# A change to a kernel

A Trainium2 kernel in Tile for eight cores. Each change is traced through the code before it is run; then its result is given, and at the end why.

## The inputs

From the reference program:

~~~python
D_MODEL = 2048
BATCH = 1
SEQ = 256
DEPTH = 2
GRID_W = 64
CTX_LEN = 256
HEAD_DIM = 128
GDN_HEADS = 8
NA_HEADS = 8
GDN_WIDTH = GDN_HEADS * HEAD_DIM
NA_WIDTH = NA_HEADS * HEAD_DIM
GDN_CONV = 5
GDN_CHUNK = 64
NA_KH = 8
NA_KW = 16
SC_CONV = 3
FFN_HIDDEN = -(-8 * D_MODEL // (3 * 256)) * 256
ROPE_THETA = 10000.0
NORM_EPS = 1e-6
EVEN_SEGS = (GDN_WIDTH, GDN_WIDTH, NA_WIDTH, NA_WIDTH, 2 * GDN_HEADS, 2 * GDN_HEADS, GDN_WIDTH, NA_WIDTH, GDN_WIDTH)
N_CTX_SEGS = 6
kernel_name = 'hybrid_gdn_natten_shortconv_dit'
_drawn_inputs = setup_float32
def setup_float32(seed: int = 0) -> dict:
    key = jax.random.key(0)
    ks = iter(jax.random.split(key, 32))
    n_even, n_odd = (DEPTH + 1) // 2, DEPTH // 2
    f32 = jnp.float32
    d = D_MODEL
    def normal(shape, scale):
        return jax.random.normal(next(ks), shape, f32) * scale
    def gain(shape):
        return 1.0 + normal(shape, 0.02)
    dt = jnp.exp(jax.random.uniform(next(ks), (n_even, 2, GDN_HEADS), f32,
                                    minval=math.log(1e-3), maxval=math.log(1e-1)))
    a_log = jnp.log(jax.random.uniform(next(ks), (n_even, 2, GDN_HEADS), f32, minval=1.0, maxval=16.0))
    mix_w = GDN_WIDTH + NA_WIDTH
    return {
        'x': normal((BATCH, SEQ, d), 1.0),
        'c': normal((BATCH, d), 1.0),
        'ctx': normal((BATCH, CTX_LEN, d), 1.0),
        'c_ctx': normal((d,), 1.0),
        'ada_w': normal((DEPTH, d, 6 * d), 0.5 * d ** -0.5),
        'ada_b': normal((DEPTH, 6 * d), 0.02),
        'norm_mix': gain((DEPTH, d)),
        'norm_ffn': gain((DEPTH, d)),
        'ffn_w_gate': normal((DEPTH, d, FFN_HIDDEN), d ** -0.5),
        'ffn_w_up': normal((DEPTH, d, FFN_HIDDEN), d ** -0.5),
        'ffn_w_down': normal((DEPTH, FFN_HIDDEN, d), FFN_HIDDEN ** -0.5),
        'final_norm': gain((d,)),
        'ev_w_in': normal((n_even, d, sum(EVEN_SEGS)), d ** -0.5),
        'ev_conv': normal((n_even, GDN_CONV, 3 * GDN_WIDTH), GDN_CONV ** -0.5),
        'ev_a_log': a_log,
        'ev_dt_bias': dt + jnp.log(-jnp.expm1(-dt)),
        'ev_gdn_norm': gain((n_even, HEAD_DIM)),
        'ev_rpb': normal((n_even, NA_HEADS, 2 * NA_KH - 1, 2 * NA_KW - 1), 0.1),
        'ev_w_out': normal((n_even, mix_w, d), mix_w ** -0.5),
        'od_w_in': normal((n_odd, d, 3 * d), d ** -0.5),
        'od_conv': normal((n_odd, SC_CONV, d), SC_CONV ** -0.5),
        'od_w_out': normal((n_odd, d, d), d ** -0.5),
    }
def setup_float32(seed=0):
    import zlib
    import numpy as np
    out = dict(_drawn_inputs(seed))
    spreads = {}
    factors = {'norm_mix': 4.565,
     'norm_ffn': 7.271,
     'final_norm': 2.784,
     'ev_gdn_norm': 8.0,
     'ev_rpb': 8.0}
    for name, (base, spread) in spreads.items():
        noise = np.random.default_rng([zlib.crc32(name.encode()), seed]).standard_normal(out[name].shape)
        drawn = base * np.exp(spread * noise) if base else spread * noise
        out[name] = jnp.asarray(drawn.astype(out[name].dtype))
    for name, factor in factors.items():
        out[name] = (out[name] * factor).astype(out[name].dtype)
    return out
def setup_inputs():
    return {k: jnp.asarray(v).astype(jnp.bfloat16) for k, v in setup_float32(0).items()}
~~~

## The kernel

This version passes the check below. Parts that the changes do not touch are left out, as marked.

~~~python
import math
import numpy as np
import concourse.bass as bass
from concourse import mybir
bf = mybir.dt.bfloat16
f32 = mybir.dt.float32
i32 = mybir.dt.int32
AF = mybir.ActivationFunctionType
ALU = mybir.AluOpType
AX = mybir.AxisListType
ALL = ("core_a", "core_b", "hbm")
G8 = [list(range(8))]
P = 128
D = 2048
EPS = 1e-6
XP = 132
LOADS_IN_FLIGHT = 2
def input_shard_spec():
    return {
        "norm_mix": (None, ALL),
        "norm_ffn": (None, ALL),
        "final_norm": (ALL,),
# ... lines 23 to 32 left out
def _bf16(a):
    import ml_dtypes
    return np.ascontiguousarray(a).astype(ml_dtypes.bfloat16)
def _constants():
# ... lines 37 to 50 left out
    for ch in range(64):
# ... lines 52 to 57 left out
    c["na_mask"] = _bf16(np.tile(np.where(win[::-1], 0.0, -1e30).astype(np.float32), (2, 4)))
    return c
class Chains:
    def __init__(self, t):
        self.t, self.cs, self.done = t, [], {}
    def add(self, prio, gen):
        self.cs.append(dict(p=prio, g=gen, r=0.0, need=[]))
    def run(self):
        while self.cs:
# ... lines 67 to 80 left out
            except StopIteration:
                self.cs.remove(c)
                continue
            if isinstance(v, list):
                c["need"] = v
            elif isinstance(v, float):
                c["r"] = max(c["r"], v)
            else:
                self.t += v[0]
                c["r"] = self.t + v[1]
                for n in v[2:]:
                    self.done[n] = c["r"]
def kernel(tc, ins, outs):
    nc = tc.nc
    ins = {k: v[:] for k, v in ins.items()}
    V, S, T, GP, SP = nc.vector, nc.scalar, nc.tensor, nc.gpsimd, nc.sync
    sync_dep = mybir.DependencyInfo(mybir.DependencyClass.Sync, mybir.DependencyReason.DATA)
    order_dep = mybir.DependencyInfo(mybir.DependencyClass.NoSync, mybir.DependencyReason.SCHED_ONLY)
    def behind(a, b):
        tc.add_manual_dep(a.ins, b.ins.name, order_dep, reason="order")
# ... lines 101 to 103 left out
    with ExitStack() as es:
# ... lines 105 to 107 left out
        pt = pg_stack.enter_context(tc.sbuf_pool(name="pt", bufs=2))
# ... lines 109 to 112 left out
        after = []
        def load(o, i):
            ins_ = SP.dma_start(out=o, in_=i)
            k = depth[0]
            if len(loads) >= k:
                tc.add_manual_dep(ins_.ins, loads[-k].ins.name, sync_dep, reason="pace")
            while after:
                tc.add_manual_dep(ins_.ins, after.pop().ins.name, sync_dep, reason="pace")
            loads.append(ins_)
            return ins_
        def mm_ps(name="mm"):
            return pp.tile([P, 512], f32, name=name, tag="mm", bufs=3)
        def g_ps(name="g", dt=f32):
            return pp.tile([P, 512 if dt == f32 else 1024], dt, name=name, tag="gg", bufs=3)
        def l_ps(name="l", dt=f32):
            return pp.tile([P, 512 if dt == f32 else 1024], dt, name=name, tag="lv", bufs=2)
        NB = dict(G=11, F=8, D=6)
        SHP = dict(G=[P, 2048], F=[P, 4 * 704], D=[P, D])
        hist = {k: [] for k in NB}
        pend = []
        class Ld:
            def __init__(self, tag, name, src, n=None, rows=P, width=None):
                self.tag, self.name, self.src, self.n, self.rows, self.width = tag, name, src, n, rows, width
                self.t, self.ret = None, False
                pend.append(self)
            def emit(self):
                t = pw.tile(SHP[self.tag], bf, name=self.name, tag=self.tag, bufs=NB[self.tag])
# ... lines 140 to 153 left out
            def __init__(self, f):
                self.emit = f
                pend.append(self)
        class Hold:
            def __init__(self):
                pend.append(self)
        def pump():
            while pend:
                ld = pend[0]
                if isinstance(ld, Hold):
                    return
                if ld.tag:
                    h = hist[ld.tag]
                    if len(h) >= NB[ld.tag] and not h[len(h) - NB[ld.tag]].ret:
                        return
                pend.pop(0).emit()
        def release(hold, ins_):
            after.append(ins_)
            pend.remove(hold)
            pump()
        def retire(lds):
            for ld in lds:
                ld.ret = True
            pump()
        alog = pd.tile([P, 2], bf, name="alog")
        dtb = pd.tile([P, 2], bf, name="dtb")
        xin, cin = ins["x"][0], ins["ctx"][0]
        xtok = {}
        def load_tok(T_):
            src = (xin, cin)[T_ // 2]
            xtok[T_] = Ld("G", f"tok{T_}", src[(T_ % 2) * P:(T_ % 2) * P + P, :])
# ... lines 185 to 188 left out
        def load_ada(l, s):
            return [Ld("G", f"ada{l}{s}{h}", aw[l].rearrange("(k p) n -> p k n", p=P)[:, h * 8:h * 8 + 8, bass.ds(pid * 256 + s * D, 256)], n=256) for h in range(2)]
        def wk(lds, kt):
            return lds[kt // 8].t[:, kt % 8, :]
        def load_cols256(name, src):
            return [Ld("G", f"{name}{h}", src[:, h * 8:h * 8 + 8], n=256) for h in range(2)]
        def load_gate_up(l):
            return {(nm, h): Ld("F", f"{nm}{l}{h}", ins["ffn_w_" + nm][l].rearrange("(k p) n -> p k n", p=P)[:, h * 4:h * 4 + 4, :], n=704)
                    for h in range(4) for nm in ("gate", "up")}
        def load_down(l):
            return [Ld("D", f"down{l}{j}", ins["ffn_w_down"][l, j * P:j * P + (P if j < 5 else 64), :], rows=P if j < 5 else 64) for j in range(6)]
        vrow = pd.tile([P, P], bf, name="vrow")
# ... lines 201 to 206 left out
        vrow2 = pd.tile([P, P], bf, name="vrow2")
        GP.memset(vrow2[:], 0.0)
        def small_loads():
            cv = ins["ev_conv"].flatten().rearrange("(a n) -> a n", n=1024)[:, bass.ds(pid * 128, 128)]
            SP.dma_start(out=vrow2[6:21, :], in_=cv)
            SP.dma_start(out=alog[:], in_=ins["ev_a_log"].flatten().unsqueeze(0).to_broadcast([P, 2]))
            SP.dma_start(out=dtb[:], in_=ins["ev_dt_bias"].flatten().unsqueeze(0).to_broadcast([P, 2]))
            SP.dma_start(out=vrow2[0:4, :], in_=ins["norm_ffn"].rearrange("l (q p) -> (l q) p", p=P))
            SP.dma_start(out=vrow2[4:6, :], in_=ins["final_norm"].rearrange("(q p) -> q p", p=P))
            SP.dma_start(out=vrow2[21:27, :], in_=ins["od_conv"][0].rearrange("t (q p) -> (t q) p", p=P))
        ones_f = pc.tile([P, P], f32, name="ones_f")
        GP.memset(ones_f[:], 1.0)
        zer_f = pd.tile([P, P], f32, name="zer_f")
        GP.memset(zer_f[:], 0.0)
        tri = pc.tile([P, 3 * P], f32, name="tri")
        triU, triL, identf = tri[:, 0:P], tri[:, P:2 * P], tri[:, 2 * P:3 * P]
        GP.affine_select(out=identf, in_=ones_f[:], pattern=[[1, P]], compare_op=ALU.is_equal, fill=0.0, base=0, channel_multiplier=-1)
        ident = pc.tile([P, P], bf, name="ident")
        V.tensor_copy(out=ident[:], in_=identf)
        mhalf = pc.tile([P, 4], f32, name="mhalf")
# ... lines 227 to 229 left out
        flip = pd.tile([P, P], bf, name="flip")
        GP.affine_select(out=flip[:, 0:64], in_=ones_f[:, 0:64], pattern=[[1, 64]], compare_op=ALU.is_equal, fill=0.0, base=-63, channel_multiplier=1)
        GP.affine_select(out=flip[:, 64:P], in_=ones_f[:, 64:P], pattern=[[1, 64]], compare_op=ALU.is_equal, fill=0.0, base=64 - 191, channel_multiplier=1)
        negm = pd.tile([P, 2, P], f32, name="negm")
        for d in range(2):
            GP.affine_select(out=negm[:, d, :], in_=zer_f[:], pattern=[[1 - 2 * d, P]], compare_op=ALU.is_ge, fill=-1e30, base=-1, channel_multiplier=2 * d - 1)
        ones_b = pc.tile([P, 2], bf, name="ones_b")
# ... lines 237 to 247 left out
        wab_t = pd.tile([P, 16, 32], bf, name="wab")
        Fn(lambda: small_loads())
        SEG = dict(ka=0, va=1024, kb=2048, vb=3072, qa=4128, qb=5152, za=6176)
        wseg = {}
        def load_seg(sg):
            wseg[sg] = Ld("G", "w_" + sg, wi[:, :, bass.ds(pid * P + SEG[sg], P)], n=P)
        lev = pd.tile([P, 7, 256], bf, name="lev")
        rope = pd.tile([P, 640], bf, name="rope")
        cosb, sinb, rotm = rope[:, 0:256], rope[:, 256:512], rope[:, 512:640]
        gn = pd.tile([P, P], bf, name="gn")
        namask = pd.tile([P, 256], bf, name="namask")
        biasm = pd.tile([P, 2, 256], bf, name="biasm")
        xown = pd.tile([P, 2, 256], bf, name="xown")
        def na_bias():
            rpb = ins["ev_rpb"]
            for r in range(4):
                b0 = rpb.offset + (7 - r) * 31 + 15 - 63
                src = bass.AP(rpb.tensor, b0, [[1, 64], [31, 4], [1, 64]])
                SP.dma_start(out=biasm[(r % 2) * 64:(r % 2) * 64 + 64, r // 2, :].rearrange("p (j k) -> p j k", k=64), in_=src)
            SP.dma_start(out=namask[:], in_=cst["na_mask"])
            SP.dma_start(out=gn[:], in_=ins["ev_gdn_norm"][0].unsqueeze(0).to_broadcast([P, P]))
            GP.tensor_tensor(out=biasm[:], in0=biasm[:], in1=namask[:].unsqueeze(1).to_broadcast([P, 2, 256]), op=ALU.add)
        def consts():
            SP.dma_start(out=rope[:], in_=cst["rope_b"])
            SP.dma_start(out=lev[:], in_=cst["lev"].rearrange("p (a b) -> p a b", b=256))
        load_seg("ka")
        pend.insert(ka_at, pend.pop())
        Fn(lambda: depth.__setitem__(0, LOADS_IN_FLIGHT))
# ... lines 276 to 281 left out
        for sg in ("qa", "vb", "za"):
# ... lines 283 to 301 left out
        def rsqrt_pool(v, n, name, add):
            y = pt.tile([P, n], f32, name="rp_y_" + name)
            a = pt.tile([P, n], f32, name="rp_a_" + name)
            V.tensor_scalar(out=a[:], in0=v, scalar1=add, scalar2=None, op0=ALU.add)
            GP.tensor_tensor(out=y[:], in0=a[:], in1=mhalf[:, 0:n], op=ALU.pow)
            return y
        def rsqrt(v, name, mul, add, n=1):
            y = pt.tile([P, n], f32, name="rs_y_" + name)
            a = pt.tile([P, n], f32, name="rs_a_" + name)
            w = pt.tile([P, n], f32, name="rs_w_" + name)
# ... lines 312 to 322 left out
            return y
        def hk(h, kt, c0, c1):
            return h[:, kt // 2, (kt % 2) * XP + c0:(kt % 2) * XP + c1]
        wz = pd.tile([P, 512], bf, name="wz")
        V.memset(wz[:], 0.0)
        def warm(n, lhsT, rhs):
            wps = g_ps("warm")
            for _ in range(n):
                T.matmul(wps[:, 0:rhs.shape[-1]], lhsT=lhsT, rhs=rhs, start=True, stop=True)
        warm(14, wz[:, 0:P], wz[:])
        ps = g_ps("vt_ps", bf)
        T.transpose(ps[:, 0:P], vrow[:], ident[:])
        vt = pc.tile([P, 60], f32, name="vt")
        V.tensor_copy(out=vt[:], in_=ps[:, 0:60])
        wz2 = pd.tile([P, 512], bf, name="wz2")
        V.tensor_scalar(out=wz2[:], in0=wz[:], scalar1=vt[:, 0:1], scalar2=None, op0=ALU.mult)
        warm(12, wz2[:, 0:P], wz2[:])
        csf = pd.tile([P, 2, 16], f32, name="csf")
        cs = pc.tile([P, 4, 16], bf, name="cs")
        S.activation(out=csf[:].rearrange("p a b -> p (a b)"), in_=vt[:, 0:32], func=AF.Silu)
        V.tensor_copy(out=cs[:, 0:2, :], in_=csf[:])
        V.tensor_tensor(out=cs[:, 2:4, :], in0=csf[:], in1=cs[:, 0:2, :], op=ALU.subtract)
        def adab_ap(l, s):
            b = 32 + (l * 6 + s) * 2
            return vt[:, b:b + 2]
        def ada_mm(w, ps_ap, rhs):
            for q in range(2):
                for kt in range(16):
                    mv = T.matmul(ps_ap[:, q, :], lhsT=wk(w, kt)[:, q * P:(q + 1) * P], rhs=rhs(kt), start=kt == 0, stop=kt == 15)
            return mv
        psa = mm_ps("ada0a")
        psc_ = psa[:, 0:8].rearrange("p (q v) -> p q v", v=4)
        psh_ = psa[:, 8:16].rearrange("p (q v) -> p q v", v=4)
        ada_mm(wsc1, psc_, lambda kt: cs[:, :, kt])
        ada_end = ada_mm(wsh1, psh_, lambda kt: cs[:, :, kt])
        e4 = pd.tile([P, 2, 4], f32, name="e4")
# ... lines 359 to 362 left out
        eall = pd.tile([P, 8, 8], f32, name="eall")
# ... lines 364 to 367 left out
        release(e1_hold, e4_last)
        retire(wsc1 + wsh1)
        shb = pd.tile([P, 8, 2, 2], bf, name="shb")
        def hx(kt, a=0, b=512):
            return h_t[kt // 4].t[:, kt % 4, a:b]
        junk = junk_t.t
        ssq = pd.tile([P, 4, 2], f32, name="ssq")
        last_evac = {}
        def stats(T_):
            src = xtok[T_].t
            i1 = S.activation(out=junk[:, 0:1152], in_=src[:, 0:1152], func=AF.Square, accum_out=ssq[:, T_, 0:1])
            i2 = V.scalar_tensor_tensor(out=junk[:, 1152:2048], in0=src[:, 1152:2048], scalar=1.0, in1=src[:, 1152:2048], op0=ALU.mult, op1=ALU.mult, accum_out=ssq[:, T_, 1:2])
            return i1, i2
        stats(2)
        behind(stats(3)[1], e4_last)
        r4 = pd.tile([P, 4], f32, name="r4")
        rball = pd.tile([P, 512], f32, name="rball")
        def row_r(v):
            ssv = pt.tile([P, 2], f32, name="ssv")
            c = slice(v * 2, v * 2 + 2)
            first = V.tensor_tensor(out=ssv[:], in0=ssq[:, c, 0], in1=ssq[:, c, 1], op=ALU.add)
            V.tensor_copy(out=r4[:, c], in_=rsqrt(ssv[:], "s", 1.0 / D, EPS, 2)[:])
            dgs = []
            for j in range(2):
                dgt = pt.tile([P, P], f32, name="dgr", bufs=4)
                V.tensor_scalar(out=dgt[:], in0=identf, scalar1=r4[:, v * 2 + j:v * 2 + j + 1], scalar2=None, op0=ALU.mult)
                dgs.append(dgt)
            def spread():
                rbp = g_ps("rbp")
                for j in range(2):
                    T.matmul(rbp[:, j * P:(j + 1) * P], lhsT=ones_f[:], rhs=dgs[j][:], start=True, stop=True)
                S.copy(out=rball[:, v * 256:v * 256 + 256], in_=rbp[:, 0:256])
            return first, spread
        for v, pair in ((1, (2, 3)), (0, (0, 1))):
            for b in range(4):
                if v == 0 and b == 2:
                    i1, i2 = stats(1)
                    behind(i1, last_evac["S"])
                    behind(i2, last_evac["V"])
                ps = (g_ps, l_ps)[b % 2]("hT", bf)
                for i, T_ in enumerate(pair):
                    for k4 in range(4):
                        hT_last = T.transpose(ps[:, k4 * 256 + i * P:k4 * 256 + (i + 1) * P], xtok[T_].t[:, (b * 4 + k4) * P:(b * 4 + k4 + 1) * P], ident[:])
                for k4 in range(4):
                    kt = b * 4 + k4
                    c0 = (kt % 2) * 4 + v
                    sc = eall[:, kt // 2, c0:c0 + 1]
                    o, i_ = hx(kt, v * 256, v * 256 + 256), ps[:, k4 * 256:(k4 + 1) * 256]
                    if b % 2 == 0:
                        last_evac["V"] = V.tensor_scalar(out=o, in0=i_, scalar1=sc, scalar2=None, op0=ALU.mult)
                    else:
                        last_evac["S"] = S.activation(out=o, in_=i_, func=AF.Copy, scale=sc)
            if v == 1:
                i1, i2 = stats(0)
                behind(i1, last_evac["S"])
                behind(i2, last_evac["V"])
                first, spread_c = row_r(1)
                behind(first, i2)
                V.tensor_copy(out=shb[:], in_=eall[:].rearrange("p r (q e) -> p r q e", e=4)[:, :, :, 2:4])
        spread_c()
        ps = g_ps("vt2_ps", bf)
        vt2_t = T.transpose(ps[:, 0:P], vrow2[:], ident[:])
        vt2 = pc.tile([P, 27], f32, name="vt2")
        V.tensor_copy(out=vt2[:], in_=ps[:, 0:27])
        dg = pd.tile([P, 15, P], bf, name="dg")
        for j in (0, 3, 6, 9, 12, 1, 4, 7, 10, 13, 2, 5, 8, 11, 14):
            behind(GP.tensor_scalar(out=dg[:, j, :], in0=ident[:], scalar1=vt2[:, 6 + j:7 + j], scalar2=None, op0=ALU.mult), ag_e)
        retire(list(xtok.values()) + [junk_t])
        ch = Chains(27.0)
        pads = {}
        for k, n in (("ka", 2), ("va", 2), ("qa", 1)):
            pads[k] = pd.tile([P, n, 260], bf, name="pad_" + k)
            GP.memset(pads[k][:, :, 0:2], 0.0)
            GP.memset(pads[k][:, :, 258:260], 0.0)
        qbT = pd.tile([P, 256], bf, name="qbT")
        kbT = pd.tile([P, 512], bf, name="kbT")
        vbT = pd.tile([P, 512], bf, name="vbT")
        zb = pd.tile([P, 256], bf, name="zb")
        def proj_chain():
            arr = dict(ka=27.0, va=30.0, kb=36.0, qb=39.0, qa=42.0, vb=45.0, za=48.0)
            for sg in ("ka", "va", "kb", "qb", "qa", "vb", "za"):
                yield arr[sg]
                n = 512 if sg in ("ka", "va", "kb", "vb") else 256
                ps = mm_ps("pj")
                for k in range(32 if sg == "ka" else 16):
                    kt = k % 16
                    c0, c1 = ((256, 512), (0, 256))[k // 16] if sg == "ka" else (0, n)
                    mv = T.matmul(ps[:, c0:c1], lhsT=wseg[sg].t[:, kt, :], rhs=hx(kt, c0, c1), start=kt == 0, stop=kt == 15)
                    if sg == "ka" and k == 9:
                        behind(mv, hT_last)
                    if sg == "ka" and k == 16:
                        behind(mv, vt2_t)
                    if kt % 2 == 1 and (k < 15 or 15 < k < 31):
                        yield ((c1 - c0) * 0.00103, 0.0)
                bps = ps[:, 256:258] if n == 256 else g_ps("bps")[:, 0:2]
                for kt in range(16):
                    T.matmul(bps, lhsT=wseg[sg].t[:, kt, :], rhs=shb[:, kt // 2, kt % 2, :], start=kt == 0, stop=kt == 15)
                bc_ = pt.tile([P, 2], f32, name="bcol")
                V.tensor_scalar(out=bc_[:], in0=bps, scalar1=128 ** -0.5 if sg == "qb" else 1.0, scalar2=None, op0=ALU.mult)
                tp = pt.tile([P, 512], f32, name="pjt", bufs=1)
                for v in reversed(range(n // 256)):
                    V.tensor_tensor(out=tp[:, v * 256:v * 256 + 256], in0=ps[:, v * 256:v * 256 + 256], in1=rball[:, v * 256:v * 256 + 256], op=ALU.mult)
                if sg == "za":
                    zth = pt.tile([P, 256], bf, name="zth", bufs=1)
                    V.tensor_scalar(out=tp[:, 0:256], in0=tp[:, 0:256], scalar1=bc_[:, 0:1], scalar2=None, op0=ALU.add)
                    S.activation(out=zth[:], in_=tp[:, 0:256], func=AF.Tanh, scale=0.5)
                    V.scalar_tensor_tensor(out=zb[:], in0=zth[:], scalar=1.0, in1=tp[:, 0:256], op0=ALU.add, op1=ALU.mult)
                else:
                    for v in reversed(range(n // 256)):
                        if sg in pads:
                            o = pads[sg][:, v, 2:258]
                            if sg == "ka":
                                V.tensor_scalar(out=o, in0=tp[:, v * 256:v * 256 + 256], scalar1=bc_[:, v:v + 1], scalar2=None, op0=ALU.add)
                                continue
                        else:
                            o = dict(kb=kbT, vb=vbT, qb=qbT)[sg][:, v * 256:v * 256 + 256]
                        S.activation(out=o, in_=tp[:, v * 256:v * 256 + 256], func=AF.Identity, bias=bc_[:, v:v + 1], scale=128 ** -0.5 if sg == "qb" else 1.0)
                retire([wseg[sg]])
                ch.done["p_" + sg] = ch.t + 1.5
                yield (n * 0.00103, 0.0)
            retire(h_t)
        gt = {}
        pidv = V.partition_id()
        beta = pd.tile([P, 4, 2], f32, name="beta")
        nbeta = pd.tile([P, 4, 2], f32, name="nbeta")
        g8 = pd.tile([P, 4, 2], f32, name="g8")
        gc = pd.tile([P, 16], f32, name="gc")
        egc = pd.tile([P, 8], f32, name="egc")
        ekd = pd.tile([P, 8], f32, name="ekd")
        egl = pd.tile([P, 8], f32, name="egl")
        Es = {gi: pd.tile([P, 4, P], bf, name=f"Es{gi}") for gi in range(2)}
        Ei = pd.tile([P, 4, P], bf, name="Ei")
        eq = pd.tile([P, 4, P], bf, name="eq")
        idb4 = ident[:].unsqueeze(1).to_broadcast([P, 4, P])
        def gate_chain():
            yield 28.0
            pab = l_ps("pab")[:, 0:192].rearrange("p (g n) -> p g n", n=32)
            for g in range(4):
                for kt in range(16):
                    T.matmul(pab[:, g, :], lhsT=hx(kt, g * P, g * P + P), rhs=wab_t[:, kt, :], start=kt == 0, stop=kt == 15)
            for v in range(2):
                for kt in range(16):
                    T.matmul(pab[:, 4 + v, :], lhsT=shb[:, kt // 2, kt % 2, v:v + 1].to_broadcast([P, P]), rhs=wab_t[:, kt, :], start=kt == 0, stop=kt == 15)
            row_r(0)[1]()
            ab6 = pd.tile([P, 6, 4], f32, name="ab6")
            abv = pd.tile([P, 4, 4], f32, name="abv")
            V.tensor_copy(out=ab6[:].unsqueeze(3), in_=pab.rearrange("p g (a h) -> p g a h", h=8)[:, :, :, bass.ds(pidv, 1)])
            V.tensor_tensor(out=abv[:], in0=ab6[:, 0:4, :], in1=r4[:].unsqueeze(2).to_broadcast([P, 4, 4]), op=ALU.mult)
            V.tensor_tensor(out=abv[:].rearrange("p (v g) n -> p v g n", g=2), in0=abv[:].rearrange("p (v g) n -> p v g n", g=2),
                            in1=ab6[:, 4:6, :].unsqueeze(2).to_broadcast([P, 2, 2, 4]), op=ALU.add)
            nea = pd.tile([P, 2], f32, name="nea")
            V.tensor_tensor(out=g8[:], in0=abv[:, :, 0:2], in1=dtb[:].unsqueeze(1).to_broadcast([P, 4, 2]), op=ALU.add)
            S.activation(out=g8[:], in_=g8[:], func=AF.Softplus)
            S.activation(out=nea[:], in_=alog[:], func=AF.Exp)
            S.activation(out=beta[:], in_=abv[:, :, 2:4], func=AF.Tanh, scale=0.5)
            V.tensor_scalar(out=nea[:], in0=nea[:], scalar1=-1.0, scalar2=None, op0=ALU.mult)
            V.tensor_tensor(out=g8[:], in0=g8[:], in1=nea[:].unsqueeze(1).to_broadcast([P, 4, 2]), op=ALU.mult)
            V.tensor_scalar(out=beta[:], in0=beta[:], scalar1=0.5, scalar2=0.5, op0=ALU.mult, op1=ALU.add)
            V.tensor_scalar(out=nbeta[:], in0=beta[:], scalar1=-1.0, scalar2=None, op0=ALU.mult)
            yield (2.4, 3.2)
            pgc = g_ps("pgc")
            gcp = pgc[:, 0:8].rearrange("p (t d) -> p t d", d=2)
            for d in range(2):
                T.matmul(gcp[:, :, d], lhsT=(triU, triL)[d], rhs=g8[:, :, d], start=True, stop=True)
            T.matmul(pgc[:, 8:16], lhsT=ones_f[:], rhs=g8[:].rearrange("p t d -> p (t d)"), start=True, stop=True)
            V.tensor_copy(out=gc[:], in_=pgc[:, 0:16])
            gdif = pd.tile([P, 8], f32, name="gdif")
            V.tensor_tensor(out=gdif[:], in0=gc[:, 8:16], in1=gc[:, 0:8], op=ALU.subtract)
            S.activation(out=egc[:], in_=gc[:, 0:8], func=AF.Exp)
            S.activation(out=ekd[:], in_=gdif[:], func=AF.Exp)
            S.activation(out=egl[:], in_=gc[:, 8:16], func=AF.Exp)
            yield (0.5, 0.2)
            for gi in (1, 0):
                pg = g_ps("pg")
                for j in range(4):
                    n = gi * 4 + j
                    T.matmul(pg[:, j * P:(j + 1) * P], lhsT=g8[:].rearrange("p t d -> p (t d)")[:, n:n + 1].to_broadcast([P, P]),
                             rhs=(triU, triL)[n % 2], start=True, stop=True)
                df = pt.tile([P, 512], f32, name="df", bufs=2)
                for j in range(4):
                    n = gi * 4 + j
                    V.scalar_tensor_tensor(out=df[:, j * P:(j + 1) * P], in0=pg[:, j * P:(j + 1) * P], scalar=gc[:, n:n + 1],
                                           in1=negm[:, n % 2, :], op0=ALU.subtract, op1=ALU.min)
                S.activation(out=Es[gi][:].rearrange("p a b -> p (a b)"), in_=df[:], func=AF.Exp)
                if gi == 0:
                    S.activation(out=eq[:].rearrange("p a b -> p (a b)"), in_=pg[:], func=AF.Exp)
                    GP.tensor_tensor(out=Ei[:], in0=Es[0][:], in1=idb4, op=ALU.add)
                yield (1.0, 1.8, f"E{gi}")
        def gather(pairs, a2a=()):
            both = list(pairs) + list(a2a)
            with tc.collective(replica_groups=G8, shared_outs=[o for o, _ in both], sems=len(both)) as cc:
                inc = []
                for k, (o, i) in enumerate(both):
                    if k < len(pairs):
                        inc.append(cc.remote_dma_broadcast_einops(o, i, remote_sem=cc.sems[k], repeat="R p f -> S p R f"))
                    else:
                        inc.append(cc.remote_dma_broadcast_einops(o, i, remote_sem=cc.sems[k], rearrange="R p S f -> S p R f"))
                for k, (o, _) in enumerate(both):
                    cc.wait_inc(cc.sems[k], inc[k], acquire=[o])
        def conv_mm(sg):
            si = ("ka", "va", "qa").index(sg)
            n = 512 if sg != "qa" else 256
            py = g_ps("py")
            for tap in range(5):
                T.matmul(py[:, 0:n], lhsT=dg[:, tap * 3 + si, :], rhs=pads[sg][:, :, tap:tap + 256], start=tap == 0, stop=tap == 4)
            return py
        def conv_step(sg):
            n = 512 if sg != "qa" else 256
            py = conv_mm(sg)
            th = pt.tile([P, 512], f32, name="th", bufs=1)
            S.activation(out=th[:, 0:n], in_=py[:, 0:n], func=AF.Tanh, scale=0.5)
            o = pd.tile([P, n], bf, name="s2_" + sg)
            V.scalar_tensor_tensor(out=o[:], in0=th[:, 0:n], scalar=1.0, in1=py[:, 0:n], op0=ALU.add, op1=ALU.mult)
            return o
        def normed(sg, name, post, res):
# ... lines 583 to 586 left out
            sq = pt.tile([P, 512], bf, name="sq", bufs=1)
            S.activation(out=sq[:, 0:n], in_=s2[:], func=AF.Square)
            yield (n * 0.0026, 2.0)
            pn = g_ps("pn")
            for t in range(nt):
                T.matmul(pn[:, 256 + t:257 + t], lhsT=sq[:, t * P:(t + 1) * P], rhs=ones_b[:, 0:1], start=True, stop=True)
            T.matmul(pn[:, 0:256], lhsT=rotm, rhs=s2[:, 0:256], start=True, stop=True)
            vn = pt.tile([P, nt], f32, name=f"vn{nt}")
# ... lines 595 to 597 left out
            for j in range(nt):
                dgt = pt.tile([P, P], f32, name="dgr", bufs=4)
                V.tensor_scalar(out=dgt[:], in0=identf, scalar1=rk[:, j:j + 1], scalar2=post, op0=ALU.mult, op1=ALU.mult)
                dgs.append(dgt)
            a1 = pt.tile([P, 256], bf, name="rp1", bufs=1)
            a2 = pt.tile([P, 256], bf, name="rp2", bufs=1)
# ... lines 604 to 606 left out
            yield (0.25, 2.8, "n2_" + sg)
            pb = g_ps("bc")
            for j in range(nt):
                T.matmul(pb[:, j * P:(j + 1) * P], lhsT=ones_f[:], rhs=dgs[j][:], start=True, stop=True)
            o = pd.tile([P, n], bf, name=name)
# ... lines 612 to 618 left out
        def nts(gi, lv):
            o = pd.tile([P, 4, P], bf, name="nts", tag=f"nts{gi}", bufs=2)
            (V if lv < 2 else GP).tensor_tensor(out=o[:].rearrange("p (t d) n -> p t (d n)", d=2), in0=NT[gi][:].rearrange("p (t d) n -> p t (d n)", d=2),
                             in1=lev[:, lv, :].unsqueeze(1).to_broadcast([P, 2, 256]), op=ALU.mult)
            return o
        def xtile(gi, nm):
            return pd.tile([P, 4, P], bf, name=nm, tag=f"{nm}{gi}", bufs=2)
        kr = pd.tile([P, 512], bf, name="kr")
        kkp = {}
        rho = pd.tile([P, 4], f32, name="rho")
        rinv = pd.tile([P, 4], f32, name="rinv")
        vk = pd.tile([P, 4], f32, name="vk")
        nbr2 = pd.tile([P, 4, 2], f32, name="nbr2")
        br = pd.tile([P, 4, 2], f32, name="br")
        nbr = pd.tile([P, 4, 2], f32, name="nbr")
        ekr = pd.tile([P, 8], f32, name="ekr")
        def kk_of(gi):
            ps = g_ps(f"kk{gi}")
            for t in range(2):
                c = slice(gi * 256 + t * P, gi * 256 + (t + 1) * P)
                T.matmul(ps[:, t * P:(t + 1) * P], lhsT=kr[:, c], rhs=kr[:, c], start=True, stop=True)
            kkp[gi] = ps
            pk = ps.bitcast(bf) if hasattr(ps, "bitcast") else ps[:].bitcast(bf)
            for t in range(2):
                T.transpose(pk[:, 512 + t * P:512 + (t + 1) * P], kr[:, gi * 256 + t * P:gi * 256 + (t + 1) * P], ident[:])
            k_tok[gi] = pd.tile([P, 2, P], bf, name=f"ktok{gi}")
            S.copy(out=k_tok[gi][:].rearrange("p a b -> p (a b)"), in_=pk[:, 512:768])
        def kn_chain():
            yield ["p_ka"]
            py = conv_mm("ka")
            th = pt.tile([P, 512], f32, name="th", bufs=1)
            sq = pt.tile([P, 512], bf, name="sq", bufs=1)
            sx_ = pd.tile([P, 256], bf, name="s2x")
# ... lines 652 to 660 left out
            yield (0.3, 0.4)
            pn = g_ps("pn")
            for t in (2, 3, 0, 1):
                T.matmul(pn[:, 256 + t:257 + t], lhsT=sq[:, t * P:(t + 1) * P], rhs=ones_b[:, 0:1], start=True, stop=True)
            T.matmul(pn[:, 0:256], lhsT=rotm, rhs=sx_[:], start=True, stop=True)
            V.tensor_scalar(out=vk[:], in0=pn[:, 256:260], scalar1=4.0 * EPS, scalar2=None, op0=ALU.add)
            rc = pt.tile([P, 4], f32, name="rc")
            V.reciprocal(out=rc[:], in_=vk[:])
            V.tensor_tensor(out=nbr2[:], in0=nbeta[:], in1=rc[:].unsqueeze(2).to_broadcast([P, 4, 2]), op=ALU.mult)
            a1 = pt.tile([P, 256], bf, name="rp1", bufs=1)
            a2 = pt.tile([P, 256], bf, name="rp2", bufs=1)
# ... lines 672 to 686 left out
        def k_chain(gi):
            yield [f"E{gi}", "n2" if gi else "kT"]
            NT[gi] = pd.tile([P, 4, P], bf, name=f"NT{gi}")
# ... lines 690 to 694 left out
            yield (0.0, 2.4 if gi else 3.4)
            pN = g_ps("pN", bf)
            for j in range(4):
                T.transpose(pN[:, j * P:(j + 1) * P], n0[:, j, :], ident[:])
            X, XT = xtile(gi, "X"), xtile(gi, "XT")
# ... lines 700 to 702 left out
            Kg[gi] = pd.tile([P, 4, P], bf, name=f"Kg{gi}")
            kd[gi] = pd.tile([P, 4, P], bf, name=f"kd{gi}")
            yield (0.3, 1.8)
            for lv in range(1, 7):
                py = l_ps("py")
                for j in range(4):
                    T.matmul(py[:, j * P:(j + 1) * P], lhsT=Ns[:, j, :], rhs=X[:, j, :], start=True, stop=True)
                Y = pt.tile([P, 4, P], bf, name="Y", bufs=3)
# ... lines 711 to 714 left out
                if lv < 5:
                    kg_ = S.activation(out=Kg[gi][:, lv - 1, :], in_=k_tok[gi][:, (lv - 1) // 2, :], func=AF.Copy, scale=egc[:, n:n + 1])
                    if lv > 1:
                        behind(kg_, xt_last)
                if lv in (5, 6):
                    for jj in (lv * 2 - 10, lv * 2 - 9):
                        m_ = gi * 4 + jj
                        kd_ = V.tensor_scalar(out=kd[gi][:, jj, :], in0=k_tok[gi][:, jj // 2, :], scalar1=ekr[:, m_:m_ + 1], scalar2=None, op0=ALU.mult)
                        behind(kd_, y_last)
                yield (0.27, 1.2)
                Xn, XTn = xtile(gi, "X"), xtile(gi, "XT")
                if lv < 6:
                    pz = mm_ps("pz")
                    for j in range(4):
                        T.matmul(pz[:, j * P:(j + 1) * P], lhsT=XT[:, j, :], rhs=Y[:, j, :], start=True, stop=True)
                    S.copy(out=Xn[:].rearrange("p a b -> p (a b)"), in_=pz[:])
                pzt = l_ps("pzt")
                for j in range(4):
                    T.matmul(pzt[:, j * P:(j + 1) * P], lhsT=Y[:, j, :], rhs=XT[:, j, :], start=True, stop=True)
                xt_last = S.copy(out=XTn[:].rearrange("p a b -> p (a b)"), in_=pzt[:])
                X, XT = Xn, XTn
                yield (0.53, 1.0)
            yield [f"v{gi}"]
            pw_ = l_ps("pw")
            for j in range(4):
                T.matmul(pw_[:, j * P:(j + 1) * P], lhsT=Kg[gi][:, j, :], rhs=XT[:, j, :], start=True, stop=True)
            wT[gi] = pd.tile([P, 4, P], bf, name=f"wT{gi}")
            S.copy(out=wT[gi][:].rearrange("p a b -> p (a b)"), in_=pw_[:])
            pu = l_ps("pu")
            for j in range(4):
                T.matmul(pu[:, j * P:(j + 1) * P], lhsT=XT[:, j, :], rhs=v_tok[gi][:, j // 2, :], start=True, stop=True)
            u[gi] = pd.tile([P, 4, P], f32, name=f"u{gi}")
# ... lines 747 to 749 left out
        def v_chain():
# ... lines 751 to 753 left out
            yield ["rho"]
            pv = g_ps("pv", bf)
            for T_ in range(4):
                T.transpose(pv[:, T_ * P:(T_ + 1) * P], s2[:, T_ * P:(T_ + 1) * P], ident[:])
            for gi in (1, 0):
                v_tok[gi] = pd.tile([P, 2, P], bf, name=f"vtok{gi}")
# ... lines 760 to 762 left out
        qd = pd.tile([P, 4, P], bf, name="qd")
        AT = pd.tile([P, 4, P], bf, name="AT")
        def q_chain():
# ... lines 766 to 769 left out
            GP.tensor_tensor(out=qd[:].rearrange("p (t d) n -> p t d n", d=2), in0=eq[:].rearrange("p (t d) n -> p t d n", d=2),
                             in1=qT[:].rearrange("p (t n) -> p t n", n=P).unsqueeze(2).to_broadcast([P, 2, 2, P]), op=ALU.mult)
            pkq = g_ps("pkq")
            for t in range(2):
                T.matmul(pkq[:, t * P:(t + 1) * P], lhsT=kr[:, t * P:(t + 1) * P], rhs=qT[:, t * P:(t + 1) * P], start=True, stop=True)
# ... lines 775 to 778 left out
        gz = pd.tile([P, 2, P], f32, name="gz")
        def z_chain():
            yield ["p_za"]
            pz_ = g_ps("pzz", bf)
            for t in range(2):
                T.transpose(pz_[:, t * P:(t + 1) * P], zb[:, t * P:(t + 1) * P], ident[:])
            V.scalar_tensor_tensor(out=gz[:], in0=pz_[:, 0:256].rearrange("p (t n) -> p t n", n=P), scalar=0.5 * math.sqrt(P),
                                   in1=gn[:].unsqueeze(1).to_broadcast([P, 2, P]), op0=ALU.mult, op1=ALU.mult)
            yield (0.15, 0.6, "z")
        yna = pd.tile([P, 256], bf, name="yna")
        def na_chain():
            vb_tok = pd.tile([P, 4, P], bf, name="vb_tok")
            pT = pd.tile([P, 4, 256], bf, name="pT")
            yield ["p_qb"]
            prs = []
            for qt in range(2):
                ps = g_ps("sc")
                T.matmul(ps[:], lhsT=qbT[:, qt * P:(qt + 1) * P], rhs=kbT[:], start=True, stop=False)
                T.matmul(ps[:, 0:256], lhsT=flip[:], rhs=biasm[:, qt, :], start=False, stop=True)
                nmx = pt.tile([P, 1], f32, name="nmx")
                V.tensor_reduce(out=nmx[:], in_=ps[:], axis=AX.X, op=ALU.max, negate=True)
                pr_ = pt.tile([P, 512], bf, name="prob")
                sm = pt.tile([P, 1], f32, name="smx")
# ... lines 802 to 807 left out
            for qt in range(2):
                pt_ = g_ps("ppT", bf)
                for kt in range(4):
                    T.transpose(pt_[:, kt * P:(kt + 1) * P], prs[qt][:, kt * P:(kt + 1) * P], ident[:])
                S.copy(out=pT[:, :, qt * P:(qt + 1) * P], in_=pt_[:, 0:512].rearrange("p (k n) -> p k n", n=P))
                yield (0.3, 0.0)
            yield ["p_vb"]
            pv = g_ps("pvb", bf)
            for t in range(4):
                T.transpose(pv[:, t * P:(t + 1) * P], vbT[:, t * P:(t + 1) * P], ident[:])
            S.copy(out=vb_tok[:].rearrange("p a b -> p (a b)"), in_=pv[:, 0:512])
            yield (0.3, 0.0)
            yield (0.0, 0.9)
            po = g_ps("po")
            for kt in range(4):
                T.matmul(po[:, 0:256], lhsT=vb_tok[:, kt, :], rhs=pT[:, kt, :], start=kt == 0, stop=kt == 3)
# ... lines 824 to 826 left out
        ygd = pd.tile([P, 256], bf, name="ygd")
        def scan_chain():
# ... lines 829 to 831 left out
            for step in range(4):
# ... lines 833 to 835 left out
                for d in range(2):
                    t = (step % 2) if d == 0 else 1 - (step % 2)
                    j = t * 2 + d
                    vn = pd.tile([P, P], bf, name=f"vn{d}{step}")
# ... lines 840 to 849 left out
                for d in range(2):
# ... lines 851 to 855 left out
                    sb = pd.tile([P, P], bf, name=f"Sb{d}{step}")
                    sf = pt.tile([P, P], f32, name=f"Sf{d}")
# ... lines 858 to 868 left out
            vo = pt.tile([P, 2], f32, name="vo")
# ... lines 870 to 885 left out
            yt = pt.tile([P, 2, P], bf, name="yt")
# ... lines 887 to 893 left out
        ada_res = {l: pc.tile([P, 12], f32, name=f"ada_v{l}") for l in range(2)}
        def ada_seg(l, s, w):
            ps = g_ps("adar")
            pv = ps[:, 0:4].rearrange("p (q v) -> p q v", v=2)
            ada_mm(w, pv, lambda kt: cs[:, 0:3:2, kt])
            res = ada_res[l][:, s * 2:s * 2 + 2]
            V.tensor_reduce(out=res, in_=pv, axis=AX.X, op=ALU.add)
            V.tensor_tensor(out=res, in0=res, in1=adab_ap(l, s), op=ALU.add)
            retire(w)
            return res
        ada0 = {}
        xT = pc.tile([P, 2, 2, P], bf, name="xT")
        def ada_chain():
            yield 52.0
            ps = g_ps("xT_ps", bf)
            for q in range(2):
                for t in range(2):
                    T.transpose(ps[:, t * 256 + q * P:t * 256 + (q + 1) * P], xown[:, t, q * P:(q + 1) * P], ident[:])
            S.copy(out=xT[:].rearrange("p a b c -> p (a b c)"), in_=ps[:, 0:512])
# ... lines 913 to 924 left out
        def scale_vec(sc, norm_col, name):
            s_ = pc.tile([P, 2], f32, name=name)
            V.scalar_tensor_tensor(out=s_[:], in0=sc, scalar=1.0, in1=norm_col, op0=ALU.add, op1=ALU.mult)
            return s_
# ... lines 929 to 934 left out
        pt = es.enter_context(tc.sbuf_pool(name="pt2", bufs=2, reuse_waits="tile"))
        pf = es.enter_context(tc.sbuf_pool(name="pf", bufs=1, reuse_waits="tile"))
        flip5 = [0]
        def ps5(name):
            flip5[0] += 1
            return mm_ps(name) if flip5[0] % 5 < 3 else l_ps(name)
        def prescale(xprev, g, s_, name):
            sg = pf.tile([P, 2], f32, name="sg_" + name)
            V.tensor_tensor(out=sg[:], in0=g, in1=s_, op=ALU.mult)
            sx = []
            for t in range(2):
                o = pf.tile([P, 2, P], f32, name=f"sx{t}", tag=f"sx{t}", bufs=2)
                for q in range(2):
                    GP.tensor_scalar(out=o[:, q, :], in0=xprev(t)[:, q, :], scalar1=s_[:, q:q + 1], scalar2=None, op0=ALU.mult)
                sx.append(o)
            return sg, sx
        def residual(t, ps_q, g, xprev, name, pre, sh):
            sg, sx = pre
            xs = pf.tile([P, 2, XP], bf, name=f"xs{t}", tag="xs", bufs=2)
            V.memset(xs[:, :, P:XP], 0.0)
            if sh is not None:
                V.tensor_copy(out=xs[:, :, P:P + 1], in_=sh.unsqueeze(2))
            xn = pf.tile([P, 2, P], f32, name=name)
            for q in range(2):
                V.scalar_tensor_tensor(out=xs[:, q, 0:P], in0=ps_q[q], scalar=sg[:, q:q + 1], in1=sx[t][:, q, :], op0=ALU.mult, op1=ALU.add)
            for q in range(2):
                V.scalar_tensor_tensor(out=xn[:, q, :], in0=ps_q[q], scalar=g[:, q:q + 1], in1=xprev[:, q, :], op0=ALU.mult, op1=ALU.add)
            return xn, xs
# ... lines 963 to 979 left out
        def norm_gather(t, xc, xs, name, defer=False):
            sq = pf.tile([P, 2, P], bf, name="sqx", tag="sqx", bufs=2)
# ... lines 982 to 985 left out
            st = pf.tile([P, 1], f32, name="stx", tag="stx", bufs=2)
            V.tensor_copy(out=st[:], in_=ps[:, 0:1])
            h = pf.tile([P, 8, 2 * XP], bf, name="h_" + name, tag="hall", bufs=2)
            sa = pf.tile([P, 8, 1], f32, name="sa", tag="sa", bufs=2)
# ... lines 990 to 994 left out
        def row_scale(name, t, hold=None):
            h, sa, _ = nrm[name, t]
            v = pf.tile([P, 1], f32, name="rsv", tag="rsv", bufs=2)
# ... lines 998 to 1001 left out
            dgt = pf.tile([P, P], f32, name="dgt", tag="dgt", bufs=1)
# ... lines 1003 to 1005 left out
            rb = pf.tile([P, P], f32, name="rb", tag="rb", bufs=2)
            V.tensor_copy(out=rb[:], in_=ps[:, 0:P])
            nrm[name, t][2] = rb
        def hk(name, t, kt, n=P + 1):
            return nrm[name, t][0][:, kt // 2, (kt % 2) * XP:(kt % 2) * XP + n]
# ... lines 1011 to 1018 left out
        def ffn(l, gu, down, hn, g2, xprev, name, s_, sh, then, between=None, hold=None):
            pre = prescale(xprev, g2, s_, name)
            act = pf.tile([P, 2, 6, P], bf, name="act", tag="act", bufs=1)
            GP.memset(act[64:P, :, 5, :], 0.0)
            for t in range(2):
                row_scale(hn, t, hold if t == 0 else None)
                for m in range(6):
# ... lines 1026 to 1032 left out
                    tgu = pt.tile([P, 2, P], f32, name="tgu")
                    bi = pt.tile([P, 1], f32, name="bi")
# ... lines 1035 to 1042 left out
            def collect(t):
                ps = ps5("rs")
                for r in range(8):
                    rr[t, "mm"] = T.matmul(ps[:, 0:256], lhsT=ident[:], rhs=rr[t][:, r, :], start=r == 0, stop=r == 7)
                x_, xs = residual(t, [ps[:, q * P:(q + 1) * P] for q in range(2)], g2, xprev(t), f"{name}{t}", pre, sh)
                return x_, then(t, x_, xs)
            res = []
            held = []
            for t in range(2):
                ri = pf.tile([P, 8, 256], bf, name=f"ri{t}", tag="ri", bufs=2)
# ... lines 1053 to 1066 left out
                ro = pf.tile([P, 8, 256], bf, name=f"ro{t}", tag="ro", bufs=2)
# ... lines 1068 to 1071 left out
            def last():
                x_, held = collect(1)
                gather(held)
                res.append(x_)
                return rr[1, "mm"]
            return res, last
        sM1 = scale_vec(ada1[1], vt[:, 58:60], "sM1")
        def ada_late(s):
            def f():
                ada1[s] = ada_seg(1, s, wada1[s])
            return f
# ... lines 1083 to 1085 left out
        yo = [pf.tile([P, 256], bf, name=f"yo{q}") for q in range(2)]
        pr = [pf.tile([P, 258], f32, name=f"od_p{q}") for q in range(2)]
        ob = [pf.tile([P, 256], f32, name=f"od_b{q}") for q in range(2)]
        ya2 = [pf.tile([P, 8, 256], bf, name=f"yb{i}") for i in range(2)]
# ... lines 1090 to 1092 left out
        acc = [pf.tile([P, 256], f32, name=f"od_a{q}") for q in range(2)]
        for t in range(2):
            row_scale("m1", t)
            for q in range(2):
# ... lines 1097 to 1108 left out
                tm = pt.tile([P, 2, P], f32, name="od_t")
# ... lines 1110 to 1131 left out
        ot = [pf.tile([P, D], bf, name=f"ot{t}") for t in range(2)]
        eps_t = pf.tile([P, 1], f32, name="eps_t")
        GP.memset(eps_t[:], EPS)
        def finish(t):
            fa = nrm["fin", t][0]
            rf = pf.tile([P, 1], f32, name=f"rf{t}")
# ... lines 1138 to 1150 left out
        def tail(t, x_, xs):
            return norm_gather(t, x_, xs, "fin", True)
# ... lines 1153 to 1157 left out
~~~

## The check

Each version is built for the chip and then run in the instruction-level simulator with its race detector on. The run must end, and the outputs must be finite and agree with the reference within bounds. A version can fail by a data race, a semaphore race, a deadlock, NaN or inf, wrong values, a read of memory that it has not written, or a refusal by the build. The simulator fills memory that was never written with NaN and refuses most reads of bytes that still belong to an earlier tile. Tile gives a tile its slot at its first write; tiles of one tag take their slots in the order in which the code first writes them, while other ready work may be reordered; a deadlock over slots is found when the kernel is built.

## Change 1, to the kernel above

~~~diff
--- before.py
+++ after.py
@@ -393,7 +393,7 @@
                 V.tensor_scalar(out=dgt[:], in0=identf, scalar1=r4[:, v * 2 + j:v * 2 + j + 1], scalar2=None, op0=ALU.mult)
                 dgs.append(dgt)
             def spread():
-                rbp = g_ps("rbp")
+                rbp = l_ps("rbp")
                 for j in range(2):
                     T.matmul(rbp[:, j * P:(j + 1) * P], lhsT=ones_f[:], rhs=dgs[j][:], start=True, stop=True)
                 S.copy(out=rball[:, v * 256:v * 256 + 256], in_=rbp[:, 0:256])
@@ -425,10 +425,11 @@
                 behind(first, i2)
                 V.tensor_copy(out=shb[:], in_=eall[:].rearrange("p r (q e) -> p r q e", e=4)[:, :, :, 2:4])
         spread_c()
-        ps = g_ps("vt2_ps", bf)
+        ps = l_ps("vt2_ps", bf)
         vt2_t = T.transpose(ps[:, 0:P], vrow2[:], ident[:])
         vt2 = pc.tile([P, 27], f32, name="vt2")
         V.tensor_copy(out=vt2[:], in_=ps[:, 0:27])
+        spread_x = row_r(0)[1]
         dg = pd.tile([P, 15, P], bf, name="dg")
         for j in (0, 3, 6, 9, 12, 1, 4, 7, 10, 13, 2, 5, 8, 11, 14):
             behind(GP.tensor_scalar(out=dg[:, j, :], in0=ident[:], scalar1=vt2[:, 6 + j:7 + j], scalar2=None, op0=ALU.mult), ag_e)
@@ -448,17 +449,33 @@
             for sg in ("ka", "va", "kb", "qb", "qa", "vb", "za"):
                 yield arr[sg]
                 n = 512 if sg in ("ka", "va", "kb", "vb") else 256
+                if sg == "ka":
+                    tpk = pt.tile([P, 512], f32, name="pjt", bufs=1)
+                    for v in (1, 0):
+                        ps = mm_ps("pj")
+                        for kt in range(16):
+                            mv = T.matmul(ps[:, 0:256], lhsT=wseg[sg].t[:, kt, :], rhs=hx(kt, v * 256, v * 256 + 256), start=kt == 0, stop=kt == 15)
+                            if v == 1 and kt == 9:
+                                behind(mv, hT_last)
+                            if kt % 2 == 1:
+                                yield (0.26, 0.0)
+                        for kt in range(16):
+                            T.matmul(ps[:, 256:257], lhsT=wseg[sg].t[:, kt, :], rhs=shb[:, kt // 2, kt % 2, v:v + 1], start=kt == 0, stop=kt == 15)
+                        if v == 0:
+                            spread_x()
+                        tp = tpk[:, v * 256:v * 256 + 256]
+                        V.tensor_tensor(out=tp, in0=ps[:, 0:256], in1=rball[:, v * 256:v * 256 + 256], op=ALU.mult)
+                        V.tensor_scalar(out=pads[sg][:, v, 2:258], in0=tp, scalar1=ps[:, 256:257], scalar2=None, op0=ALU.add)
+                    retire([wseg[sg]])
+                    ch.done["ka_x"] = ch.t
+                    ch.done["p_ka"] = ch.t + 1.5
+                    yield (0.3, 0.0)
+                    continue
                 ps = mm_ps("pj")
-                for k in range(32 if sg == "ka" else 16):
-                    kt = k % 16
-                    c0, c1 = ((256, 512), (0, 256))[k // 16] if sg == "ka" else (0, n)
-                    mv = T.matmul(ps[:, c0:c1], lhsT=wseg[sg].t[:, kt, :], rhs=hx(kt, c0, c1), start=kt == 0, stop=kt == 15)
-                    if sg == "ka" and k == 9:
-                        behind(mv, hT_last)
-                    if sg == "ka" and k == 16:
-                        behind(mv, vt2_t)
-                    if kt % 2 == 1 and (k < 15 or 15 < k < 31):
-                        yield ((c1 - c0) * 0.00103, 0.0)
+                for kt in range(16):
+                    T.matmul(ps[:, 0:n], lhsT=wseg[sg].t[:, kt, :], rhs=hx(kt, 0, n), start=kt == 0, stop=kt == 15)
+                    if kt % 2 == 1 and kt < 15:
+                        yield (n * 0.00103, 0.0)
                 bps = ps[:, 256:258] if n == 256 else g_ps("bps")[:, 0:2]
                 for kt in range(16):
                     T.matmul(bps, lhsT=wseg[sg].t[:, kt, :], rhs=shb[:, kt // 2, kt % 2, :], start=kt == 0, stop=kt == 15)
@@ -476,9 +493,6 @@
                     for v in reversed(range(n // 256)):
                         if sg in pads:
                             o = pads[sg][:, v, 2:258]
-                            if sg == "ka":
-                                V.tensor_scalar(out=o, in0=tp[:, v * 256:v * 256 + 256], scalar1=bc_[:, v:v + 1], scalar2=None, op0=ALU.add)
-                                continue
                         else:
                             o = dict(kb=kbT, vb=vbT, qb=qbT)[sg][:, v * 256:v * 256 + 256]
                         S.activation(out=o, in_=tp[:, v * 256:v * 256 + 256], func=AF.Identity, bias=bc_[:, v:v + 1], scale=128 ** -0.5 if sg == "qb" else 1.0)
@@ -500,7 +514,7 @@
         eq = pd.tile([P, 4, P], bf, name="eq")
         idb4 = ident[:].unsqueeze(1).to_broadcast([P, 4, P])
         def gate_chain():
-            yield 28.0
+            yield ["ka_x"]
             pab = l_ps("pab")[:, 0:192].rearrange("p (g n) -> p g n", n=32)
             for g in range(4):
                 for kt in range(16):
@@ -508,7 +522,6 @@
             for v in range(2):
                 for kt in range(16):
                     T.matmul(pab[:, 4 + v, :], lhsT=shb[:, kt // 2, kt % 2, v:v + 1].to_broadcast([P, P]), rhs=wab_t[:, kt, :], start=kt == 0, stop=kt == 15)
-            row_r(0)[1]()
             ab6 = pd.tile([P, 6, 4], f32, name="ab6")
             abv = pd.tile([P, 4, 4], f32, name="abv")
             V.tensor_copy(out=ab6[:].unsqueeze(3), in_=pab.rearrange("p g (a h) -> p g a h", h=8)[:, :, :, bass.ds(pidv, 1)])
~~~

### Trace

1. The diff, hunk by hunk.
 - `spread()` takes `rbp` from `l_ps` (tag "lv", 2 slots) instead of `g_ps` (tag "gg", 3 slots).
 - `vt2_ps` moves to "lv". `spread_x = row_r(0)[1]` runs the Vector half of `row_r(0)` early (`ssv`, `r4[:, 0:2]`, two `dgr` tiles).
 - Segment "ka" becomes its own branch: one `pjt` tile, two `mm` banks, bias in column 256 of each bank, `spread_x()` before the v=0 evacuation, new name "ka_x". The common loop loses its "ka" cases, including `behind(mv, vt2_t)`.
 - The old "ka" write to `pads` goes.
 - `gate_chain` starts on `["ka_x"]` instead of 28.0.
 - `row_r(0)[1]()` leaves `gate_chain`.

2. PSUM space and shapes. The three tags hold 3 + 3 + 2 = 8 slots of 2 KiB, which is all 8 banks, and no tag or buffer count changes. `l_ps("vt2_ps", bf)` is [P, 1024] bf16 = 2048 bytes, and `l_ps("rbp")` is [P, 512] f32 = 2048 bytes. The `hT` tiles already use "lv" in bf16. Space closes.

3. Can the "lv" order deadlock? First writes in code order near the change are: `hT` for v=0, b=1 and b=3; `rbp` of `spread_c`; `vt2_ps`; `rbp` of `spread_x`; then `pab`. With two slots, `rbp` of `spread_c`, `vt2_ps`, the second `rbp` and `pab` each take a slot that an earlier tile of this list has freed; what frees them is the b=1 evacuation, the b=3 evacuation, the `S.copy` of each `rbp` and `V.tensor_copy(out=vt2[:], ...)`. Every wait points to earlier code. None of these tiles is held across a yield: `spread_x()` writes and evacuates at once, and `pab` is read into `ab6` before the gate's first tuple yield. Later "lv" users in `k_chain` come after `E{gi}`. No cycle appears.

4. Are the `dgr` tiles still whole when `spread_x` reads them? `dgr` has `bufs=4`. `row_r(1)` takes two and `row_r(0)` two, so four may be live. The next printed user is `normed`, with the same tag; a fifth write waits for the `spread_c` matmuls. A seventh may have to wait for the `spread_x` matmuls, which should then be earlier code. `normed` needs later convolution inputs, whose projections follow "ka" in the same generator, while `spread_x()` is called inside "ka". `kn_chain` starts on "p_ka", set after it. This closes for the printed lines; parts of `normed` and `kn_chain` are left out.

5. Are the inputs of the early `row_r(0)` written? It reads `ssq[:, 0:2, 0]` and `ssq[:, 0:2, 1]`. `stats(0)` is called at the end of v=1, and `stats(1)` at v=0, b=2; both precede `spread_x = ...`. The middle of `rsqrt` is left out, but it is the same call. `r4[:, 0:2]` is now written before the chains start, so the gate's read `in1=r4[:]...` still finds all four columns.

6. Walk "ka". First trip, v=1: `ps = mm_ps("pj")`; kt=0 has `start`, kt=15 has `stop`, with `rhs=hx(kt, 256, 512)` and output `ps[:, 0:256]`. At kt=9 the order edge is on `hT_last`, an earlier instruction. Yields come at kt = 1, 3, ..., 15; chains resumed in between use other banks. Then 16 matmuls write `ps[:, 256:257]`.
 Second trip, v=0: a new "mm" slot and `hx(kt, 0, 256)`. With three slots and `ada0a` earlier, two held at once fit.

7. Does the second group's `start=True` damage the first? The Trainium skill's PSUM page says that `first_mm` clears the written bits of the whole bank in the quadrants, not the data, and harm comes only when another group there is still open. Columns 0:256 ended at kt=15 before column 256 started, and nothing accumulates there later. The data survive.

8. Is the bias the same value? `shb` is [P, 8, 2, 2]; the removed code used both columns and then `bc_[:, v:v + 1]`, with scale 1.0 for "ka". Now column `v:v + 1` goes straight into `ps[:, 256:257]`. The result is `ps * rball + bias` in both versions. The pointer scalar sits in PSUM while `in0=tp` is in SBUF. The PSUM page limits Vector to one tensor input from PSUM and says that pointer scalars do not count; f32 at byte 1024 is aligned. The output is bf16 in SBUF, not PSUM. The operand closes as legal.

9. Is `rball` written before each read? v=1 reads `rball[:, 256:512]`, written by `spread_c()`. v=0 reads `rball[:, 0:256]`, and `spread_x()` is called just above, in the same trip. The closure takes `v` from the argument of `row_r(0)`, not from the loop. The ScalarE copy and the Vector read are ordered by Tile's tracking. "va" onward reads both halves later.

10. `pjt` with `bufs=1`: `tpk` is first written at v=1 and last read at v=0; "va" creates the next `pjt` after that, in the same generator. No two are needed together. `ps`, `tp` and `tpk` are locals of the generator, and `spread_x` is defined before `run`.

11. The removed `behind(mv, vt2_t)` was an order hint between two TensorE instructions. Does any data depend on it? `vt2` is read by the `dg` builds, which carry a tracked dependency on the copy. Nothing rests on the hint.

12. The gate now starts later. Could `kn_chain` read `nbeta` before the gate writes it? `kn_chain` starts on "p_ka" and reads `nbeta[:]` after `yield (0.3, 0.4)`. The gate writes `nbeta` before its first tuple yield. In "ka", `ka_x` is `ch.t` and `p_ka` is `ch.t + 1.5`, then `yield (0.3, 0.0)` moves time by 0.3. At that point the gate is ready and `kn_chain` is 1.2 short.
 Could the projection chain win until then? In the old code `row_r(0)[1]()` sat in the gate and "ka" read `rball[:, 0:256]` at its end. For that version to be right, the gate, ready at 28.0, had to be picked over the always-ready projection during "ka" (16 yields of about 0.26 from 27.0). So the selection favours a ready gate over the projection. The body of `run` and the priorities are left out, but this evidence puts the gate first, before `kn_chain` is eligible.

13. Can the gate wait for ever on "ka_x"? The projection waits on no name, only on times, and sets `ch.done["ka_x"]` at the end of its first segment. `kn_chain` already begins with a list yield, so a list start is a handled form. `g8`, `beta` and `E1`, `E0` follow as before.

14. Remaining neighbours: `retire([wseg[sg]])` comes after the last "ka" matmuls are traced, and `retire(h_t)` still ends the projection; the gate reads `h_t` well before that by step 12. The common loop's `n` and `bps` lines are equal to the old ones for the other six segments.

15. Weighing: no fault is found. The riskiest new access is the v=0 read of `rball[:, 0:256]`, closed by `if v == 0: spread_x()` directly above it. Second is the order of `nbeta`, closed by the 1.5 offset of "p_ka" and the selection shown by the old code. The PSUM pointer scalar is a small remaining risk. The forecast is a pass.

Verdict before the run: it passes the check (chance of passing: 86 in 100).

### Result

The version passed the check.

## Why change 1 passed

A near version read memory that it had not written, or went out of bounds:

~~~text
concourse.bass_interp.WorkerFailure: Worker process crashed during simulation: 1 (exit code 1), 2 (exit code 1), 3 (exit code 1), 4 (exit code 1), 5 (exit code 1), 6 (exit code 1), 7 (exit code 1), 8 (exit code 1)
Worker 1 raised RuntimeError: Attempt to read data for sbuf tensor rball_313 (id: 51) accessed memory that's uninitialized
(The other workers' errors are in this exception's `raised`, and on stderr.)
~~~

From that version to this one:

~~~diff
--- before.py
+++ after.py
@@ -430,4 +430,5 @@
         vt2 = pc.tile([P, 27], f32, name="vt2")
         V.tensor_copy(out=vt2[:], in_=ps[:, 0:27])
+        spread_x = row_r(0)[1]
         dg = pd.tile([P, 15, P], bf, name="dg")
         for j in (0, 3, 6, 9, 12, 1, 4, 7, 10, 13, 2, 5, 8, 11, 14):
@@ -461,4 +462,6 @@
                         for kt in range(16):
                             T.matmul(ps[:, 256:257], lhsT=wseg[sg].t[:, kt, :], rhs=shb[:, kt // 2, kt % 2, v:v + 1], start=kt == 0, stop=kt == 15)
+                        if v == 0:
+                            spread_x()
                         tp = tpk[:, v * 256:v * 256 + 256]
                         V.tensor_tensor(out=tp, in0=ps[:, 0:256], in1=rball[:, v * 256:v * 256 + 256], op=ALU.mult)
@@ -520,5 +523,4 @@
                 for kt in range(16):
                     T.matmul(pab[:, 4 + v, :], lhsT=shb[:, kt // 2, kt % 2, v:v + 1].to_broadcast([P, P]), rhs=wab_t[:, kt, :], start=kt == 0, stop=kt == 15)
-            row_r(0)[1]()
             ab6 = pd.tile([P, 6, 4], f32, name="ab6")
             abv = pd.tile([P, 4, 4], f32, name="abv")
~~~

The easiest place to break was the first read of `rball[:, 0:256]`. In the kernel before the change, `row_r(0)[1]()` in `gate_chain` wrote that half, and the gate, started by `yield 28.0`, was traced during "ka" before its evacuation. After the change the gate waits on `["ka_x"]`, and "ka" sets that name only after its v=0 pass has read the half.

The line that keeps it right is `if v == 0:` / `spread_x()`, above `V.tensor_tensor(out=tp, ... in1=rball[:, v * 256:v * 256 + 256], ...)`; `spread_x = row_r(0)[1]` prepares it earlier.

The near version lacks both lines and keeps `row_r(0)[1]()` in the gate. Its v=1 read of columns 256:512 is covered by `spread_c()`, but its v=0 read of columns 0:256 is traced before any writer. Tile can order a read only behind writes already traced, so the simulator reported `rball_313` as "uninitialized". The message names the tensor; the columns and the reading instruction follow from the code. The deciding rule, that the columns a Vector read of a tile covers must have a writer earlier in trace order, is shown by the code and the message together.

The trace in hindsight. The forecast was right, and step 9 decided it: `spread_x()` stands above the v=0 read in the same trip. The near version confirms the danger there.

The count in step 4 holds: with `bufs=4`, tiles one and two belong to `row_r(1)`, three and four to `row_r(0)`; the fifth and sixth wait for the first pair. Step 12 is false in "16 yields of about 0.26 from 27.0": the old condition `kt % 2 == 1 and (k < 15 or 15 < k < 31)` leaves out k = 15 and k = 31, so the old "ka" loop had 14 such yields, and 16 is the count of the new branch. The time still passes 28.0 within "ka", so the step's conclusion does not change.

Step 12 rested on the left-out body of `run` and the priorities; its inference that a ready gate beats the projection was a guess from the old code. The pass settles, for the simulator, the `nbeta` order and the PSUM pointer scalar; on a chip neither was run.

To carry over. When a chain's start is changed from a time to a name that another chain sets, check that nothing the setting chain reads before that name is still written only by the waiting chain.
